# A change to a kernel

A Trainium2 kernel in raw Bass. Each change is traced through the code before it is run; then its result is given, and at the end why.

## The inputs

From the reference program:

~~~python
D_MODEL = 1024
BATCH = 1
SEQ = 128
DEPTH = 1
DEC_BATCH = 1
DEC_SEQ = 512
PAST_LEN = 128
GRID_W = 64
SSD_EXPAND = 2
SSD_D_INNER = SSD_EXPAND * D_MODEL
SSD_HEADDIM = 64
SSD_HEADS = SSD_D_INNER // SSD_HEADDIM
SSD_GROUPS = 8
D_STATE = 128
CONV_W = 5
CHUNK = 128
XBC_DIM = SSD_D_INNER + 2 * SSD_GROUPS * D_STATE
N_HEADS = 16
N_KV_HEADS = 4
HEAD_DIM = D_MODEL // N_HEADS
Q_BLOCK = 128
ROPE_THETA = 10000.0
N_KEYS = 128
N_EXPERTS = N_KEYS * N_KEYS
PEER_HEADS = 8
PEER_TOPK = 16
PEER_DQ = 256
TOK_BLOCK = 128
EPS = 1e-6
IN_SIZES = (SSD_D_INNER, XBC_DIM, SSD_HEADS, SSD_HEADS, N_HEADS * HEAD_DIM,
            N_KV_HEADS * HEAD_DIM, N_KV_HEADS * HEAD_DIM, D_MODEL, D_MODEL)
IN_DIM = SSD_D_INNER + XBC_DIM + 2 * SSD_HEADS + N_HEADS * HEAD_DIM + 2 * N_KV_HEADS * HEAD_DIM + 2 * D_MODEL
kernel_name = "hybrid_ssd_gqa_peer_diffusion_step"
~~~

The reference program's inputs, by name, type and shape:

~~~text
x_prompt: float32 [1, 128, 1024]
x_sample: float32 [1, 512, 1024]
cache_k: float32 [1, 1, 128, 4, 64]
cache_v: float32 [1, 1, 128, 4, 64]
state_ssm_fwd: float32 [1, 1, 32, 64, 128]
state_ssm_bwd: float32 [1, 1, 32, 64, 128]
c: float32 [1, 1024]
c_ctx: float32 [1024]
w_ada: float32 [1, 1024, 6144]
b_ada: float32 [1, 6144]
norm1_w: float32 [1, 1024]
norm2_w: float32 [1, 1024]
w_in: float32 [1, 1024, 9792]
conv_w: float32 [1, 5, 4096]
conv_b: float32 [1, 4096]
a_log_f: float32 [1, 32]
a_log_b: float32 [1, 32]
dt_bias_f: float32 [1, 32]
dt_bias_b: float32 [1, 32]
d_skip: float32 [1, 32]
ssd_norm_w: float32 [1, 2048]
w_ssd_out: float32 [1, 2048, 1024]
q_norm_w: float32 [1, 64]
k_norm_w: float32 [1, 64]
w_attn_out: float32 [1, 1024, 1024]
w_o: float32 [1, 1024, 1024]
w_pq: float32 [1, 1024, 2048]
peer_keys: float32 [1, 8, 2, 128, 128]
peer_u: float32 [1, 16384, 1024]
peer_v: float32 [1, 16384, 1024]
final_norm_w: float32 [1024]
~~~

## The kernel

This version passes the check below. Parts that the changes do not touch are left out, as marked.

~~~python
from contextlib import ExitStack
import concourse.bass as bass
from concourse import mybir
F32 = mybir.dt.float32
F32R = mybir.dt.float32r
U32 = mybir.dt.uint32
BF16 = mybir.dt.bfloat16
ALU = mybir.AluOpType
ACT = mybir.ActivationFunctionType
AX = mybir.AxisListType
P = 128
D = 1024
KD = D // P
T = 640
NT = T // P
TH = T // 2
EPS = 1e-6
UC = 256
# ... lines 19 to 21 left out
NH, NKV, HD = 16, 4, 64
# ... lines 23 to 34 left out
N_TOK = 6
# ... lines 36 to 47 left out
U_TOK = 0
U_SSD = U_TOK + N_TOK
# ... lines 50 to 60 left out
class Stream:
    def __init__(self, nc, K):
        self.nc, self.K = nc, K
    def load(self, sp, n, slot):
        K = self.K
# ... lines 66 to 69 left out
    def hi(self, act, n, slot, tensor_through=True):
        K = self.K
        act.wait_ge(K.w_loaded[slot], (n - slot + 2) * 8)
        if tensor_through:
            act.wait_ge(K.hilo_free, n + 1)
        self.nc.scalar.activation(K.whi[slot][:, :], K.raw[slot][:, :], ACT.Copy).then_inc(K.w_hi_done, 1)
    def lo(self, dve, n, slot):
        K = self.K
        dve.wait_ge(K.w_hi_done, n + 1)
        self.nc.vector.tensor_tensor(K.wlo[slot][:, :], K.raw[slot][:, :], K.whi[slot][:, :].bitcast(F32),
                                     ALU.subtract).then_inc(K.w_lo_done, 1)
    def ready(self, pe, n):
        pe.wait_ge(self.K.w_lo_done, n + 1)
def mm3(nc, out, lhs, rhs, first, last):
    (lh, ll), (rh, rl) = lhs, rhs
    nc.tensor.matmul(out, lh, rh, start=first, stop=False)
    nc.tensor.matmul(out, lh, rl, start=False, stop=False)
    return nc.tensor.matmul(out, ll, rh, start=False, stop=last)
def phase_modulate(nc, K, ctx):
    S = Stream(nc, K)
    sem = K.phase_semaphores(ctx)
    sb = lambda n, s, d=F32: ctx.enter_context(nc.sbuf_tensor(n, s, d))
    qt, kt = K.QT[:, :, :].rearrange("p k t -> p (k t)"), K.KT[:, :, :].rearrange("p k t -> p (k t)")
    ada = ([K.raw[0], K.raw[1], qt[:, 0:8 * UC], qt[:, 8 * UC:16 * UC], kt[:, 0:8 * UC]]
# ... lines 94 to 100 stand in the diff
    rstd = sb("rstd", [P, NT])
    b_col = sb("b_col", [P, 48])
# ... lines 103 to 112 stand in the diff
    sq_done = sem("m_sq"); ms_done = sem("m_ms"); rt_done = sem("m_rt"); rstd_done = sem("m_rstd")
    xn_done = sem("m_xn"); xT_done = sem("m_xT"); xT_ev = sem("m_xT_ev"); dt_mm = sem("m_dt_mm"); dt_ev = sem("m_dt_ev"); hf_done = sem("m_hf"); hhi_done = sem("m_hhi"); hlo_done = sem("m_hlo")
    dtw_in = sem("m_dtw_in"); dtw_hi = sem("m_dtw_hi"); dtw_lo = sem("m_dtw_lo")
    row_done = sem("m_row_done"); col_done = sem("m_col"); modc_done = sem("m_modc"); scale_done = sem("m_scale")
    block = K.block
    @block.sync
    def _(sp):
        K.enter(sp)
        sp.dma_start(cT[:, :, :], K.c_cols).then_inc(c_in, 16)
        sp.dma_start(xt[:, :, :], K.x.rearrange("(t p) d -> p t d", p=P)).then_inc(x_in, 16)
        for u in range(8):
            sp.dma_start(ada[u][:, :], K.w_ada[u]).then_inc(ada_in[u], 16)
        sp.dma_start(dtw[:, :], K.w_dt).then_inc(dtw_in, 16)
        sp.wait_ge(ada_used, 1)
# ... lines 127 to 131 left out
    def _(pool):
        K.enter(pool)
        nc.gpsimd.memset(K.ident[:, :], 0.0).then_inc(zeroed, 1)
        nc.gpsimd.memset(K.ones[:, :], 1.0).then_inc(zeroed, 1)
# ... lines 136 to 138 left out
        nc.gpsimd.affine_select(out=K.tri_le[:, :], in_=K.ones[:, :], compare_op=ALU.is_ge, fill=0.0, base=0,
                                pattern=[[1, P]], channel_multiplier=-1).then_inc(iota_done, 1)
        nc.gpsimd.affine_select(out=K.tri_gt[:, :], in_=K.ones[:, :], compare_op=ALU.is_gt, fill=0.0, base=0,
                                pattern=[[-1, P]], channel_multiplier=1).then_inc(iota_done, 1)
        nc.gpsimd.affine_select(out=K.tri_ge[:, :], in_=K.ones[:, :], compare_op=ALU.is_ge, fill=0.0, base=0,
                                pattern=[[-1, P]], channel_multiplier=1).then_inc(iota_done, 1)
        nc.gpsimd.affine_select(out=K.tri_lt[:, :], in_=K.ones[:, :], compare_op=ALU.is_gt, fill=0.0, base=0,
                                pattern=[[1, P]], channel_multiplier=-1).then_inc(iota_done, 1)
        nc.gpsimd.iota(K.iota[:, :], pattern=[[1, P]], base=0, channel_multiplier=0,
                       allow_small_or_imprecise_dtypes=True).then_inc(iota_done, 1)
        K.leave(pool)
    @block.scalar
    def _(act):
# ... lines 152 to 157 left out
        for t in range(NT):
            if t:
                act.wait_ge(sq_done, t)
            nc.scalar.activation(sq, xt[:, t, :], ACT.Square, accum_out=ssq[:, t:t + 1]).then_inc(sq_done, 1)
        act.wait_ge(ms_done, 1)
        nc.scalar.activation(rstd[:, :], ssq[:, :], ACT.Sqrt).then_inc(rt_done, 1)
        for t in range(NT):
            for h in range(2):
                act.wait_ge(xT_done, 2 * t + h + 1)
                nc.scalar.activation(xT[:, 4 * h:4 * h + 4, t * P:(t + 1) * P], ps_x[t % 3][h][:, :, :], ACT.Copy).then_inc(xT_ev, 1)
# ... lines 168 to 185 stand in the diff
        K.enter(dve)
        def split(kd):
            dve.wait_ge(hf_done, 2 * kd + 2)
            nc.vector.tensor_copy(K.hT[0][:, kd, :], xT[:, kd, :]).then_inc(hhi_done, 1)
            dve.wait_ge(hhi_done, kd + 1)
            nc.vector.tensor_tensor(K.hT[1][:, kd, :], xT[:, kd, :], K.hT[0][:, kd, :].bitcast(F32), ALU.subtract).then_inc(hlo_done, 1)
        nc.vector.memset(ps_row[:, :], 0.0).then_inc(row_zero, 1)
        dve.wait_ge(sq_done, NT)
        nc.vector.tensor_scalar(ssq[:, :], ssq[:, :], 1.0 / D, EPS, ALU.mult, ALU.add).then_inc(ms_done, 1)
# ... lines 195 to 197 left out
        for t in range(NT):
            nc.vector.tensor_scalar(xt[:, t, :], xt[:, t, :], rstd[:, t:t + 1], None, ALU.mult).then_inc(xn_done, 1)
        dve.wait_ge(small, 32)
        dve.wait_ge(col_done, 1)
        for b in range(2):
            nc.vector.tensor_tensor(modc[:, 8 * b:8 * b + 8, :].rearrange("p (j h) c -> p j h c", h=2),
                                    ps_col[:, 2 * b:2 * b + 2, :].rearrange("p h (j x) -> p j h x", j=4)[:, :, :, 0:2],
                                    b_col[:, 8 * b:8 * b + 8].rearrange("p (j h) -> p j h", h=2).unsqueeze(3).to_broadcast([P, 4, 2, 2]),
                                    ALU.add).then_inc(modc_done, 1)
        dve.wait_ge(modc_done, 2)
        nc.vector.tensor_copy(K.add1[:, :, :], modc[:, 0:8, :]).then_inc(scale_done, 1)
        nc.vector.tensor_scalar(K.mul1[:, :, :], modc[:, 8:16, :], 1.0, None, ALU.add).then_inc(scale_done, 1)
        dve.wait_ge(scale_done, 2)
# ... lines 211 to 222 stand in the diff
        pe.sem_inc(K.hilo_free, 2)
        def transposes(t):
            pe.wait_ge(xn_done, t + 1)
            for h in range(2):
                if t >= 3:
                    pe.wait_ge(xT_ev, 2 * (t - 3) + h + 1)
                for k in range(4):
                    kd = 4 * h + k
                    mm = nc.tensor.transpose(ps_x[t % 3][h][:, k, :], xt[:, t, kd * P:(kd + 1) * P], K.ident[:, :])
                mm.then_inc(xT_done, 1)
# ... lines 233 to 236 left out
        pe.wait_ge(row_zero, 1)
        for b in range(2):
            for j in range(4):
                pe.wait_ge(ada_in[4 * b + j], 16)
            for k in range(KD):
                for j in range(4):
                    mm = nc.tensor.matmul(ps_row[32 * j:32 * j + 2, b * UC:(b + 1) * UC], K.silu_c[:, k, :],
                                          ada[4 * b + j][:, k * UC:(k + 1) * UC], start=(k == 0), stop=(k == KD - 1))
            pe.drain().then_inc(ada_used, 1)
        pe.wait_ge(row_done, 1)
# ... lines 247 to 262 stand in the diff
    sem = K.phase_semaphores(ctx)
    sb = lambda n, s, d=F32: ctx.enter_context(nc.sbuf_tensor(n, s, d))
# ... lines 265 to 275 stand in the diff
    xdt = sb("xdt", [P, NT, 64]); ax = sb("ax", [P, NT, 64]); ex = sb("ex", [P, NT, 64])
# ... lines 277 to 288 left out
    ada_in = [sem(f"t_ada_in{j}") for j in range(4)]; ada_used = sem("t_ada_used")
    row_zero = sem("t_row_zero"); row_ev = sem("t_row_ev"); grow_done = sem("t_grow")
    mm_done = sem("t_mm"); sq_done = sem("t_sq"); ms_done = sem("t_ms"); rt_done = sem("t_rt"); x_read = sem("t_x_read")
    v_done = sem("t_v"); src_done = sem("t_src"); ck_done = sem("t_ck"); k0_done = sem("t_k0"); tr_done = sem("t_tr"); tr_ev = sem("t_tr_ev")
    modc_done = sem("t_modc"); scale_done = sem("t_scale")
    dt_mm = sem("t_dt_mm"); chain = sem("t_chain"); ex_done = sem("t_ex"); ax_done = sem("t_ax")
    na_done = sem("t_na"); dtA_done = sem("t_dtA"); cum_mm = sem("t_cum_mm"); cum_exp = sem("t_cum_exp")
    k_out = sem("t_k_out"); v_out = sem("t_v_out"); g_out = sem("t_g_out")
    bc = lambda ap: ap.partition_broadcast(P).rearrange("p o h -> p (o h)")
# ... lines 298 to 304 stand in the diff
            n = NT * (2 * i + 1) + AT[t]
            if n < NT * N_TOK:
                follows.setdefault((n // NT, n % NT), []).append(chunk(i, t))
            else:
                tail.append(chunk(i, t))
    ORDER = [g for u in range(N_TOK) for t in range(NT) for g in follows.get((u, t), [])] + tail
    turn = {g: n for n, g in enumerate(ORDER)}
    block = K.block
    @block.sync
    def _(sp):
        K.enter(sp)
# ... lines 316 to 323 stand in the diff
        sp.dma_start(nega[:, 32:64], bc(K.a_log_b)).then_inc(par_in, 16)
        sp.dma_start(wq[:, :], bc(K.q_norm_w)).then_inc(nrm_in, 16)
# ... lines 326 to 332 stand in the diff
        sp.wait_ge(brow_zero, 1)
        for j in range(4):
            for i, part in enumerate((2, 5)):
                sp.dma_start(b_row[32 * j:32 * j + 2, i * UC:(i + 1) * UC],
                             K.b_ada[:, part * D + j * UC:part * D + (j + 1) * UC].partition_broadcast(2).rearrange("a o d -> a (o d)")).then_inc(brow_in, 16)
        S.load(sp, 3, 1)
        ada_load(1)
# ... lines 340 to 348 left out
        sp.wait_ge(v_done, 1)
        sp.dma_start(K.out_new_v, K.vals[:, 0, :]).then_inc(v_out, 16)
        sp.wait_ge(grow_done, 1)
        for j in range(4):
            for i in range(2):
                sp.dma_start(K.gates[0:2, i * D + j * UC:i * D + (j + 1) * UC], b_row[32 * j:32 * j + 2, i * UC:(i + 1) * UC]).then_inc(g_out, 16)
# ... lines 355 to 358 left out
        K.leave(sp)
# ... lines 360 to 365 stand in the diff
            for f in range(2):
# ... lines 367 to 373 left out
    def _(act):
        K.enter(act)
        def square(i, t):
            act.wait_ge(mm_done, NT * i + t + 1)
            n = (QH if i < 2 else KH) * HD
            nc.scalar.activation(sq[t % 2][:, 0:n], ps[t][:, 0:n], ACT.Square).then_inc(sq_done, 1)
            if i == 2:
                nc.scalar.activation(K.vals[:, t, :], ps[t][:, n:2 * UC], ACT.Copy).then_inc(v_done, 1)
# ... lines 382 to 386 left out
        def evacuate(g):
# ... lines 388 to 391 left out
            else:
                i, t = (g - 1) // NT, (g - 1) % NT
                cols = slice(t * P, (t + 1) * P)
                out = K.QT[:, 4 * i:4 * i + 4, cols] if i < 2 else K.KT[:, :, cols]
            nc.scalar.activation(out, ps_t[n % 2][:, :, :], ACT.Copy).then_inc(tr_ev, 1)
        act.wait_ge(par_in, 64)
# ... lines 398 to 409 stand in the diff
            if i == 0:
# ... lines 411 to 414 left out
            square(i, 3)
# ... lines 416 to 428 stand in the diff
            for t in range(2, NT):
                evacuate(chunk(i, t))
            if i < PAIRS - 1:
                S.hi(act, 2 * i + 4, 0)
        K.leave(act)
    @block.vector
    def _(dve):
# ... lines 436 to 442 left out
        def normed(i, t):
# ... lines 444 to 452 left out
            if i == 2:
                dve.wait_ge(v_done, t + 1)
            nc.vector.tensor_tensor(heads(x), heads(ps[t][:, 0:n * HD]), s.unsqueeze(2).to_broadcast([P, n, HD]),
                                    ALU.mult).then_inc(x_read, 1)
            dve.wait_ge(x_read, c + 1)
            if turn[g] >= 3 and g >= 4:
                dve.wait_ge(tr_done, turn[g - 3] + 1)
            kd = o[:, :].rearrange("p (h c d) -> p h c d", h=KH, c=2)
            if t == 0:
# ... lines 462 to 464 left out
                else:
# ... lines 466 to 468 left out
                    nc.vector.tensor_copy(kd[:, :, 1, :], heads(kn0[:, :])).then_inc(src_done, 1)
# ... lines 470 to 475 left out
            qo = (o[:, :] if i < 2 else kd[:, :, 0, :]).rearrange("p (h a f d) -> p h a f d" if i < 2 else "p h (a f d) -> p h a f d", a=2, f=2, d=16)
            for f, (j, op) in enumerate(((0, ALU.subtract), (1, ALU.add))):
                link(nc.vector.tensor_tensor(t1[:, 0:n], a, tab(0, j), ALU.mult))
                link(nc.vector.tensor_tensor(t2[:, 0:n], b, tab(1, 1 - j), ALU.mult))
                last = nc.vector.tensor_tensor(qo[:, :, :, f, :], t1[:, 0:n], t2[:, 0:n], op)
                if f == 0 or i == 2:
                    link(last)
                else:
# ... lines 484 to 489 stand in the diff
        dve.wait_ge(par_in, 64)
        dve.wait_ge(dt_mm, 1)
# ... lines 492 to 498 stand in the diff
        link(nc.vector.tensor_tensor(sr[:, :, :], ex[:, :, :], pl[:, :, :], ALU.mult))
# ... lines 500 to 505 left out
        dve.wait_ge(na_done, 1)
# ... lines 507 to 522 stand in the diff
                dve.wait_ge(tr_done, turn[COLS] + 1)
                for b in range(2):
                    nc.vector.tensor_tensor(modc[:, 8 * b:8 * b + 8, :].rearrange("p (j h) c -> p j h c", h=2),
                                            ps_t[turn[COLS] % 2][:, 2 * b:2 * b + 2, :].rearrange("p h (j x) -> p j h x", j=4)[:, :, :, 0:2],
                                            b_col[:, 24 + 8 * b:32 + 8 * b].rearrange("p (j h) -> p j h", h=2).unsqueeze(3).to_broadcast([P, 4, 2, 2]),
                                            ALU.add).then_inc(modc_done, 1)
                dve.wait_ge(modc_done, 2)
# ... lines 530 to 537 left out
        dve.wait_ge(ada_used, 4)
        nc.vector.tensor_tensor(b_row[:, :], ps_row[:, :], b_row[:, :], ALU.add).then_inc(grow_done, 1)
        K.leave(dve)
    @block.tensor
    def _(pe):
        K.enter(pe)
        def rows(b):
            for j in range(4):
                pe.wait_ge(ada_in[j], 16 * (b + 1))
            for kd in range(KD):
                for j in range(4):
                    nc.tensor.matmul(ps_row[32 * j:32 * j + 2, b % 2 * UC:(b % 2 + 1) * UC], K.silu_c[:, kd, :],
                                     ada[j][:, kd * UC:(kd + 1) * UC], start=(kd == 0), stop=(kd == KD - 1))
            pe.drain().then_inc(ada_used, 1)
        def transposes(g):
# ... lines 553 to 561 left out
            for j in range(4):
                if g == 0:
                    src = ckd[:, j, :, :].rearrange("p c d -> p (c d)")
                else:
# ... lines 566 to 576 stand in the diff
                for kd in range(KD):
                    mm = mm3(nc, ps[t][:, s * UC:(s + 1) * UC], (K.hT[0][:, kd, tc], K.hT[1][:, kd, tc]),
                             (wh[:, kd, :], wl[:, kd, :]), kd == 0, kd == KD - 1)
                if s == 1:
                    mm.then_inc(mm_done, 1)
                if t == NT - 1:
# ... lines 583 to 601 stand in the diff
        unit(3)
        pe.wait_ge(row_ev, 1)
        rows(2)
        unit(4)
# ... lines 606 to 611 stand in the diff
    S = Stream(nc, K)
    sem = K.phase_semaphores(ctx)
    sb = lambda n, s, d=F32: ctx.enter_context(nc.sbuf_tensor(n, s, d))
    SCALE = float(HD) ** -0.5
    STEPS = [(hp, qt) for hp in range(NH // 2) for qt in range(1, NT)]
    PARTS = [(hp, half) for hp in range(NH // 2) for half in range(2)]
    BEGIN = {4 * hp + 2 * half: i for i, (hp, half) in enumerate(PARTS)}
    END = {4 * hp + 2 * half + 1: i for i, (hp, half) in enumerate(PARTS)}
    J = len(STEPS)
# ... lines 621 to 626 left out
    part_of = lambda j: 2 * STEPS[j][0] + (STEPS[j][1] > 2)
    first = lambda j: STEPS[j][1] == 1
    prob = [sb(f"a_p{i}", [P, 2, KW]) for i in range(2)]; prob0 = sb("a_pfirst", [P, 2, P])
    PT = [sb(f"a_pT{i}", [P, 2, NT, 2 * P]) for i in range(2)]; PT0 = sb("a_pTfirst", [P, 2, P])
    nb = sb("a_nb", [P, J, 2, 2]); nmax = sb("a_nmax", [P, J, 2, 2]); sm = sb("a_sum", [P, J, 2, 2]); rc = sb("a_rc", [P, J, 2, 2])
    ps_s = ctx.enter_context(nc.psum_tensor("a_ps", [P, 2, 2 * 512], F32))
    ps_t = ctx.enter_context(nc.psum_tensor("a_pst", [P, 4, P], F32))
    ps_o = ctx.enter_context(nc.psum_tensor("a_pso", [P, 512], F32))
    sc_done = sem("a_sc"); mx_done = sem("a_mx"); nb_done = sem("a_nb"); exp_done = sem("a_exp"); rc_done = sem("a_rc")
    pn_done = sem("a_pn"); pT_done = sem("a_pT"); ptev = sem("a_ptev"); pv_done = sem("a_pv"); oev = sem("a_oev")
# ... lines 637 to 643 stand in the diff
        sp.wait_ge(silu_done, g + 1)
        sp.dma_start(K.xc_dram[g], xc[g % 2][:, :, :].rearrange("p m t -> p (m t)")).then_inc(xc_out[g % 2], 16)
# ... lines 646 to 660 left out
    def _(pool):
        K.enter(pool)
        nc.gpsimd.memset(cin[:, :, :], 0.0).then_inc(zero, 1)
        K.clear_previous(pool)
# ... lines 665 to 671 stand in the diff
                pe.wait_ge(exp_done, 2 * j)
            def score(e, at, n, q_tile, key):
                rows = slice(64 * e, 64 * e + 64)
                return nc.tensor.matmul(ps_s[:, e, at:at + n], K.QT[rows, hp, q_tile * P:(q_tile + 1) * P],
                                        K.KT[rows, hp // 2, key:key + n], start=True, stop=True)
            for e in range(2):
                score(e, 0, 512, qt, P)
            if first(j):
# ... lines 680 to 695 left out
        def pv(i):
            hp, half = PARTS[i]
            kv = slice((hp // 2) * HD, (hp // 2 + 1) * HD)
            rows = [slice(64 * e, 64 * e + 64) for e in range(2)]
# ... lines 700 to 708 left out
        def piece(p):
            m, half = p // 2, p % 2
            u = m // 2
            if p % 4 == 0:
                S.ready(pe, U_SSD + u)
            if half == 0 and m:
                pe.wait_ge(cin_done, m)
            wh, wl = (x[u % 2][:, :].rearrange("p (k c) -> p k c", k=KD) for x in (K.whi, K.wlo))
            ah, al = K.hT
            cols = slice((m % 2) * P, (m % 2 + 1) * P)
            for k in range(4 * half, 4 * half + 4):
                for lhs, rhs, f, l in ((wh, ah, k == 0, False), (wh, al, False, False), (wl, ah, False, k == KD - 1)):
                    for h in range(2):
# ... lines 722 to 737 stand in the diff
        K.leave(pe)
    @block.vector
    def _(dve):
# ... lines 741 to 780 left out
        for j in range(J + 2):
            if j - 2 in END and j < J + 1:
                output(END[j - 2])
            if j < J:
                maxima(j)
            if 1 <= j < J:
                for w in range(TAPS[0]):
                    convolve(j - 1, w)
# ... lines 789 to 794 stand in the diff
                for w in range(TAPS[0], CW):
# ... lines 796 to 799 left out
        K.last_output = lambda dve: output(len(PARTS) - 1)
        K.last_convolution = last_convolution
        K.leave(dve)
    @block.scalar
    def _(act):
# ... lines 805 to 816 left out
        def evacuate(j, e):
# ... lines 818 to 826 left out
            nc.scalar.activation(PT[i % 2][:, e, 4, at:at + P], last_turn, ACT.Copy).then_inc(ptev, 1)
# ... lines 828 to 852 left out
        K.last_silu = lambda act: silu(GROUPS - 1)
        K.leave(act)
    K.last_store, K.xc_out = (lambda sp: store_xc(sp, GROUPS - 1)), xc_out
    K.all_sums, K.outputs_copied = pv_done, oev
def phase_attn_out(nc, K, ctx):
    S = Stream(nc, K)
    sem = K.phase_semaphores(ctx)
    sb = lambda n, s, d=F32: ctx.enter_context(nc.sbuf_tensor(n, s, d))
    oT = [sb(f"g_oT{i}", [P, KD, T], F32R) for i in range(2)]
    yb = [sb(f"g_yb{i}", [P, 4, TH]) for i in range(2)]
    ps = [[ctx.enter_context(nc.psum_tensor(f"g_ps{s}{i}", [P, TH], F32)) for i in range(4)] for s in range(2)]
# ... lines 864 to 884 left out
    def _(pe):
        K.enter(pe)
        for i in range(N_AT):
# ... lines 888 to 891 left out
            wh, wl = (x[s][:, :].rearrange("p (k c) -> p k c", k=KD) for x in (K.whi, K.wlo))
# ... lines 893 to 937 left out
    K.yb_evicted, K.yb_out = ev_done, out_done
def phase_ssd(nc, K, ctx):
    S = Stream(nc, K)
    sem = K.phase_semaphores(ctx)
    sb = lambda n, s, d=F32: ctx.enter_context(nc.sbuf_tensor(n, s, d))
    pb = lambda n, s: ctx.enter_context(nc.psum_tensor(n, s, F32))
    XW = HPG * HP
    STEPS = GROUPS * NT
# ... lines 946 to 983 left out
    PIECES = [(u, i) for u in range(N_ZG) for i in range(NT if u % 2 == 0 else 4)]
    def pieces_by(q):
        last = len(PIECES) - 4
# ... lines 987 to 1118 left out
    def _(pe):
# ... lines 1120 to 1169 left out
        def piece(u, i):
            s = u % 2
            if i == 0:
                S.ready(pe, U_ZG + u)
            wh, wl = (x[s][:, :].rearrange("p (k c) -> p k c", k=KD) for x in (K.whi, K.wlo))
            if s == 0:
                n, tc = u // 2 * NT + i, slice(i * P, (i + 1) * P)
                if n:
                    pe.wait_ge(z_copied, n)
                for k in range(KD):
                    mm = mm3(nc, ps_z[:, :], (K.hT[0][:, k, tc], K.hT[1][:, k, tc]), (wh[:, k, :], wl[:, k, :]),
                             k == 0, k == KD - 1)
                mm.then_inc(z_mm, 1)
            else:
                m, half = i // 2, i % 2
                n = u // 2 * 2 + m
                if half == 0 and n:
                    pe.wait_ge(g_copied, n)
                cols = slice(m * P, (m + 1) * P)
                for k in range(4 * half, 4 * half + 4):
                    for lhs, rhs, first, last in ((wh, K.hT[0], k == 0, False), (wh, K.hT[1], False, False),
                                                  (wl, K.hT[0], False, k == KD - 1)):
                        for h in range(2):
                            mm = nc.tensor.matmul(ps_g[:, h, 0:TH], lhs[:, k, cols], rhs[:, k, h * TH:(h + 1) * TH],
                                                  start=first, stop=last)
                if half:
                    mm.then_inc(g_mm, 1)
# ... lines 1197 to 1370 left out
def phase_ssd_out(nc, K, ctx):
    S = Stream(nc, K)
    sem = K.phase_semaphores(ctx)
    sb = lambda n, s, d=F32: ctx.enter_context(nc.sbuf_tensor(n, s, d))
# ... lines 1375 to 1378 left out
    K.merged_hi_last = sb("o_mhl", [P, 2, T], F32R)
# ... lines 1380 to 1385 left out
    K.merged_hi = sb("o_mh", [P, 6, T], F32R)
    ps = [[ctx.enter_context(nc.psum_tensor(f"o_ps{s}{i}", [P, 512], F32)) for i in range(4)] for s in range(2)]
# ... lines 1388 to 1405 left out
    def _(sp):
        K.enter(sp)
        def rows(g):
            if g >= 3:
                sp.wait_ge(tr_done, 4 * (g - 2))
            sp.dma_start(y[g % 3][:, :, :], K.y_dram[:, g * GW:(g + 1) * GW].rearrange("(t p) c -> p t c", p=P)).then_inc(y_in[g % 3], 16)
# ... lines 1412 to 1585 left out
    K.all_products, K.merged_split = mm_done, ml
def phase_mix_out(nc, K, ctx):
    S = Stream(nc, K)
    sem = K.phase_semaphores(ctx)
    sb = lambda n, s, d=F32: ctx.enter_context(nc.sbuf_tensor(n, s, d))
# ... lines 1591 to 1600 left out
    ps = [ctx.enter_context(nc.psum_tensor(f"x_ps{t}", [P, 2 * UC], F32)) for t in range(NT)]
    ps_x = [ctx.enter_context(nc.psum_tensor(f"x_px{i}", [P, 4, P], F32)) for i in range(3)]
# ... lines 1603 to 1628 left out
    def _(pe):
# ... lines 1630 to 1639 left out
        for n in range(U_O, U_PQ):
            i, s = (n - U_O) // 2, n % 2
            S.ready(pe, n)
            wh, wl = (w[s][:, :].rearrange("p (k c) -> p k c", k=KD) for w in (K.whi, K.wlo))
# ... lines 1644 to 1667 left out
    def _(act):
# ... lines 1669 to 1677 left out
        def modulated(t):
            for h in range(2):
                n = half(t, h)
                act.wait_ge(tr_done, n + 1)
                for k in range(4):
                    kd = 4 * h + k
# ... lines 1684 to 1743 left out
def phase_route(nc, K, ctx):
    S = Stream(nc, K)
    sem = K.phase_semaphores(ctx)
    sb = lambda n, s, d=F32: ctx.enter_context(nc.sbuf_tensor(n, s, d))
# ... lines 1748 to 1764 left out
    ps_S = ctx.enter_context(nc.psum_tensor("r_psS", [P, 2, TS], F32))
    ps_D = [ctx.enter_context(nc.psum_tensor(f"r_psD{m}", [P, TD], F32)) for m in range(2)]
    ps = [ps_S[:, 0, :], ps_D[0][:, :], ps_S[:, 1, :], ps_D[1][:, :]]
    ps_k = [ctx.enter_context(nc.psum_tensor(f"r_pk{i}", [P, 2, 2, NKEYS], F32)) for i in range(3)]
    ps_u = [ctx.enter_context(nc.psum_tensor(f"r_pu{m}", [P, TD], F32)) for m in range(2)]
    ps_t = ps_u[1][:, :].rearrange("p (r c) -> p r c", r=3)
# ... lines 1771 to 1794 left out
    def _(pool):
        K.enter(pool)
        for h in range(LOOKED_UP):
# ... lines 1798 to 1805 left out
            pair = found.rearrange("p (c t) n -> p c t n", c=2)
# ... lines 1807 to 1812 left out
    def _(pe):
        K.enter(pe)
        def queries(h, s):
# ... lines 1816 to 1818 left out
            wh, wl = (w[s][:, :].rearrange("p (k c) -> p k c", k=KD) for w in (K.whi, K.wlo))
# ... lines 1820 to 1922 left out
    def _(dve):
# ... lines 1924 to 1972 left out
        def look_up(h):
# ... lines 1974 to 1980 left out
            pair = found.rearrange("p (c t) n -> p c t n", c=2)
# ... lines 1982 to 2002 left out
def phase_gates(nc, K, ctx):
    sem = K.phase_semaphores(ctx)
    sb = lambda n, s, d=F32: ctx.enter_context(nc.sbuf_tensor(n, s, d))
    TB, Q, HOT = 64, 8, 3
    STEPS, BLOCKS = TB // Q, TD // TB
# ... lines 2008 to 2014 left out
    ps = [[ctx.enter_context(nc.psum_tensor(f"e_ps{u}{i}", [P, Q // 2, P], F32)) for i in range(2)] for u in range(2)]
    ps_iota = ctx.enter_context(nc.psum_tensor("e_iota", [P, P], F32))
    iota_done = sem("e_iota_done"); id_done = sem("e_id"); row_mm = sem("e_row_mm"); row_done = sem("e_row")
    hot_done = sem("e_hot"); weighted = sem("e_weighted"); mm_done = sem("e_mm"); ev_done = sem("e_ev")
    out = K.g_out
    K.ae_in = sem("p_ae_in"); K.ve_in = [sem("p_ve_in0"), sem("p_ve_in1")]
    K.gate_products, K.gates_copied, K.rows_copied, K.last_gates = mm_done, ev_done, row_done, stage[(BLOCKS - 1) % 2]
    block = K.block
    @block.sync
    def _(sp):
# ... lines 2025 to 2031 left out
        for b in range(G_PAIRED):
            sp.wait_ge(ev_done, 2 * STEPS * (b + 1))
            rows = K.g_pairs[:, :, b].rearrange("n j i t -> j n (i t)")
# ... lines 2035 to 2060 left out
    def _(pe):
        K.enter(pe)
        def rows(t):
            if t:
                pe.wait_ge(row_done, 2 * t)
            for k in range(KD):
                o = ps_h[k // 4][:, k % 4, :]
                nc.tensor.matmul(o, K.h2S[0][:, k, t * P:(t + 1) * P], identr[:, :], start=True, stop=False)
                mm = nc.tensor.matmul(o, K.h2S[1][:, k, t * P:(t + 1) * P], identr[:, :], start=False, stop=True)
            mm.then_inc(row_mm, 1)
# ... lines 2071 to 2102 left out
def phase_experts(nc, K, ctx):
    sem = K.phase_semaphores(ctx)
    sb = lambda n, s, d=F32: ctx.enter_context(nc.sbuf_tensor(n, s, d))
    TB = 64
    CYCLE, LEAD = 6, 4
    PART = (0, 3, 6, 8, 10, 12)
    R = N_PLAIN
    early_of = lambda r: ((r - LEAD) // CYCLE, (r - LEAD) % CYCLE) if LEAD <= r < R - LEAD else None
    COUNT = [4 if early_of(r) is None else (5, 5, 5, 4, 5, 4)[early_of(r)[1]] for r in range(R)]
# ... lines 2112 to 2228 left out
    def _(pe):
        K.enter(pe)
        def hidden(r):
            slot = slot_of(u_unit(r))
            pe.wait_ge(K.w_lo_done, u_unit(r) + 1)
            wh, wl = (x[slot][:, :].rearrange("p (k c) -> p k c", k=KD) for x in (K.whi, K.wlo))
# ... lines 2235 to 2243 left out
        def output(r):
# ... lines 2245 to 2247 left out
            first, last = r == 0, r == R - 1
# ... lines 2249 to 2328 left out
    def _(dve):
# ... lines 2330 to 2338 left out
        def gated(n, a):
            dve.wait_ge(g_in[n % 2], 32 * (n // 2 + 1))
            for c in range(2):
                rows = a[:, c, :].rearrange("p (b t) -> p b t", t=TB)
# ... lines 2343 to 2374 left out
        for r in range(R):
            first = COUNT[r] - 2
# ... lines 2377 to 2447 left out
def run_phase(nc, K, phase, begins=True, ends=True):
    if begins:
        K.new_ctx, K.new_sems, K.phases_left = ExitStack(), [], K.phases_run
        K.phases_run += 1
    phases_left, sem_ctx, sems = K.phases_left, K.new_ctx, K.new_sems
    def phase_semaphores(ctx):
        def sem(name):
            sems.append(sem_ctx.enter_context(nc.semaphore(name)))
            return sems[-1]
        return sem
    def clear_previous(pool):
        if begins:
            for s in K.previous_sems:
                pool.sem_clear(s)
    def enter(engine):
        if begins and phases_left:
            engine.wait_ge(K.left, 5 * phases_left)
    def leave(engine):
        if ends:
            engine.drain().then_inc(K.left, 1)
    K.phase_semaphores, K.clear_previous, K.enter, K.leave = phase_semaphores, clear_previous, enter, leave
    with ExitStack() as ctx:
        phase(nc, K, ctx)
    if ends:
        K.previous_ctx.close()
        K.previous_ctx, K.previous_sems = K.new_ctx, K.new_sems
def build(nc, K):
    ctx = ExitStack()
    with ctx:
        sb = lambda n, s, d=F32: ctx.enter_context(nc.sbuf_tensor(n, s, d))
        sem = lambda n: ctx.enter_context(nc.semaphore(n))
        K.raw = [sb(f"w_raw{i}", [P, 8 * UC]) for i in range(2)]
        K.whi = [sb(f"w_hi{i}", [P, 8 * UC], F32R) for i in range(2)]
        K.wlo = [sb(f"w_lo{i}", [P, 8 * UC], F32R) for i in range(2)]
        K.w_loaded = [sem("w_loaded0"), sem("w_loaded1")]
        K.previous_ctx, K.previous_sems = ExitStack(), []
        K.left, K.phases_run = sem("phases_left"), 0
        K.block = ctx.enter_context(nc.Block())
        K.w_hi_done, K.w_lo_done, K.hilo_free = (sem(n) for n in ("w_hi_done", "w_lo_done", "hilo_free"))
        K.ident, K.ones, K.iota = sb("ident", [P, P]), sb("ones", [P, P]), sb("iota", [P, P])
        K.tri_le, K.tri_gt, K.tri_ge, K.tri_lt = (sb(n, [P, P]) for n in ("tri_le", "tri_gt", "tri_ge", "tri_lt"))
        K.mul1, K.add1, K.mul2, K.add2 = (sb(n, [P, KD, 2]) for n in ("mul1", "add1", "mul2", "add2"))
        K.silu_c = sb("silu_c", [P, KD, 2])
        K.ssq = sb("ssd_ssq", [P, NT, GROUPS])
        K.dt, K.dtA = sb("dt", [P, NT, 64]), sb("dtA", [P, NT, 64])
        K.decay = sb("decay", [P, 6, NT * HEADS])
        with ExitStack() as h_ctx:
            K.hT = [h_ctx.enter_context(nc.sbuf_tensor(f"hT{i}", [P, KD, T], F32R)) for i in range(2)]
            with ExitStack() as o:
                K.QT = o.enter_context(nc.sbuf_tensor("QT", [P, KD, T], F32))
# ... lines 2498 to 2505 stand in the diff
        K.so_free = sem("so_free")
        with ExitStack() as m:
            K.merged = m.enter_context(nc.sbuf_tensor("merged", [P, KD, T], F32))
        K.merged_lo = sb("merged_lo", [P, KD, T], F32R)
        with ExitStack() as yc:
            K.yT = [yc.enter_context(nc.sbuf_tensor(f"yT{i}", [P, DI // P, T], F32R)) for i in range(2)]
            run_phase(nc, K, phase_ssd_out, ends=False)
        K.h2D = [sb(f"h2D{i}", [P, KD, TD], F32R) for i in range(2)]
        flat = K.merged[:, :, :].rearrange("p k t -> p (k t)")
        K.hrow, K.ysum = (flat[:, i * NTS * D:(i + 1) * NTS * D].rearrange("p (t d) -> p t d", t=NTS) for i in range(2))
        K.sidx, K.sgate = (flat[:, 4 * D + i * NTS * SLOTS:4 * D + (i + 1) * NTS * SLOTS].bitcast(d).rearrange("p (t s) -> p t s", t=NTS)
                           for i, d in enumerate((U32, F32)))
        K.g_out = [sem("g_out0"), sem("g_out1")]
        K.gathered = [sem(f"gathered{b}") for b in range(RING)]
# ... lines 2520 to 2529 left out
        run_phase(nc, K, phase_experts, begins=False)
# ... lines 2531 to 2534 left out
def kernel(**inputs):
# ... lines 2536 to 2541 left out
    z, xs, bc, cc, dtw, qkv, ga, gb = np.split(w_in, [2048, 4096, 5120, 6144, 6208, 7744, 8768], axis=1)
# ... lines 2543 to 2581 left out
    K = Shared()
# ... lines 2583 to 2590 left out
        setattr(K, name, nc.dram_tensor(name, shape, F32, kind="Internal").ap())
# ... lines 2592 to 2597 left out
~~~

## The check

Each version is built for the chip and then run in the instruction-level simulator with its race detector on. The run must end, and the outputs must be finite and agree with the reference within bounds. A version can fail by a data race, a semaphore race, a deadlock, NaN or inf, wrong values, a read of memory that it has not written, or a refusal by the build. The simulator fills memory that was never written with NaN and refuses most reads of bytes that still belong to an earlier tile.

## Change 1, to the kernel above

~~~diff
--- before.py
+++ after.py
@@ -94,7 +94,6 @@
            + [sb(f"m_ada{i}", [P, 8 * UC]) for i in range(3)])
     dtw = sb("m_dtw", [P, KD * 64])
     cT = sb("cT", [P, KD, 2])
-    xt = sb("xt", [P, NT, D])
     xT = sb("xT", [P, KD, T])
     sq = xT[:, :, :].rearrange("p k t -> p (k t)")[:, 0:D]
     ssq = sb("ssq", [P, NT])
@@ -103,10 +102,14 @@
     n1 = sb("n1", [P, KD])
     row = sb("m_row", [P, 2 * UC])
     modc = sb("modc", [P, 16, 2])
+    with ExitStack() as x_ctx:
+        xt = x_ctx.enter_context(nc.sbuf_tensor("xt", [P, NT, D], F32))
+    dtwh, dtwl = sb("m_dtwh", [P, KD * 64], F32R), sb("m_dtwl", [P, KD * 64], F32R)
     dtT = K.decay[:, :, :].rearrange("p r x -> p (r x)")
-    ps_row = ctx.enter_context(nc.psum_tensor("ps_row", [P, 2 * UC], F32))
-    ps_col = ctx.enter_context(nc.psum_tensor("ps_col", [P, 4, P], F32))
-    ps_x = [[ctx.enter_context(nc.psum_tensor(f"ps_x{b}{i}", [P, 4, P], F32)) for i in range(2)] for b in range(3)]
+    quarters = lambda bank: bank[:, :].rearrange("p (a c) -> p a c", a=4)
+    ps_row, ps_col = K.bank[5], quarters(K.bank[6])
+    ps_x = [[quarters(K.bank[b]) for b in pair] for pair in ((0, 1), (2, 3), (4, 7))]
+    ps_dt = [K.bank[6], K.bank[7]]
     small = sem("m_small"); c_in = sem("m_c_in"); x_in = sem("m_x_in")
     ada_in = [sem(f"m_ada_in{u}") for u in range(8)]; ada_used = sem("m_ada_used"); row_zero = sem("m_row_zero")
     silu_done = sem("m_silu"); ident_done = sem("m_ident"); iota_done = sem("m_iota"); zeroed = sem("m_zeroed")
@@ -168,18 +171,19 @@
         act.wait_ge(ada_used, 2)
         nc.scalar.activation(row[:, :], ps_row[:, :], ACT.Copy).then_inc(row_done, 1)
         act.wait_ge(dtw_in, 16)
-        nc.scalar.activation(K.whi[1][:, 0:KD * 64], dtw[:, :], ACT.Copy).then_inc(dtw_hi, 1)
+        act.wait_ge(xT_done, 2 * NT)
+        nc.scalar.activation(dtwh[:, :], dtw[:, :], ACT.Copy).then_inc(dtw_hi, 1)
+        S.hi(act, 0, 0)
         act.wait_ge(xT_ev, 2 * NT)
         act.wait_ge(scale_done, 4)
         for kd in range(KD):
             for g, cols in ((group(0), slice(0, P)), (group(1), slice(P, T))):
                 nc.scalar.activation(xT[:, kd, cols], xT[:, kd, cols], ACT.Identity, scale=K.mul1[:, kd, g:g + 1],
                                      bias=K.add1[:, kd, g:g + 1]).then_inc(hf_done, 1)
-            if kd == 3:
-                S.hi(act, 0, 0)
+        S.hi(act, 1, 1)
         act.wait_ge(dt_mm, 1)
         for h in range(2):
-            nc.scalar.activation(dtT[0:64, h * TH:(h + 1) * TH], ps_x[0][h][:, :, :].rearrange("p a c -> p (a c)")[0:64, 0:TH], ACT.Copy).then_inc(dt_ev, 1)
+            nc.scalar.activation(dtT[0:64, h * TH:(h + 1) * TH], ps_dt[h][0:64, 0:TH], ACT.Copy).then_inc(dt_ev, 1)
         K.leave(act)
     @block.vector
     def _(dve):
@@ -211,12 +215,14 @@
         for g in range(2):
             nc.vector.tensor_tensor(K.mul1[:, :, g], K.mul1[:, :, g], n1[:, :], ALU.mult).then_inc(scale_done, 1)
         dve.wait_ge(dtw_hi, 1)
-        nc.vector.tensor_tensor(K.wlo[1][:, 0:KD * 64], dtw[:, :], K.whi[1][:, 0:KD * 64].bitcast(F32), ALU.subtract).then_inc(dtw_lo, 1)
+        nc.vector.tensor_tensor(dtwl[:, :], dtw[:, :], dtwh[:, :].bitcast(F32), ALU.subtract).then_inc(dtw_lo, 1)
+        S.lo(dve, 0, 0)
         for kd in range(KD):
             split(kd)
-            if kd == 6:
-                S.lo(dve, 0, 0)
+        S.lo(dve, 1, 1)
         K.leave(dve)
+    K.x_turned, K.ada_taken, K.steps_split, K.steps_moved, K.lows_done = xT_done, ada_used, dtw_lo, dt_ev, hlo_done
+    K.steps_mm, K.masks_made = dt_mm, iota_done
     @block.tensor
     def _(pe):
         K.enter(pe)
@@ -247,16 +253,23 @@
         for c in range(4):
             mm = nc.tensor.transpose(ps_col[:, c, :], row[:, c * P:(c + 1) * P], K.ident[:, :])
         mm.then_inc(col_done, 1)
-        dtwh, dtwl = (x[1][:, 0:KD * 64].rearrange("p (k c) -> p k c", k=KD) for x in (K.whi, K.wlo))
+        dth, dtl = (x[:, :].rearrange("p (k c) -> p k c", k=KD) for x in (dtwh, dtwl))
         pe.wait_ge(dtw_lo, 1)
         pe.wait_ge(xT_ev, 2 * NT)
+        pe.wait_ge(modc_done, 2)
+        S.ready(pe, 0)
+        wh, wl = (x[0][:, :].rearrange("p (k c) -> p k c", k=KD) for x in (K.whi, K.wlo))
         for kd in range(KD):
             pe.wait_ge(hlo_done, kd + 1)
-            for lhs, rhs, first, last in ((dtwh, K.hT[0], kd == 0, False), (dtwh, K.hT[1], False, False), (dtwl, K.hT[0], False, kd == KD - 1)):
+            for lhs, rhs, first, last in ((dth, K.hT[0], kd == 0, False), (dth, K.hT[1], False, False), (dtl, K.hT[0], False, kd == KD - 1)):
                 for h in range(2):
-                    mm = nc.tensor.matmul(ps_x[0][h][:, :, :].rearrange("p a c -> p (a c)")[0:64, 0:TH], lhs[:, kd, :],
-                                          rhs[:, kd, h * TH:(h + 1) * TH], start=first, stop=last)
-        mm.then_inc(dt_mm, 1)
+                    mm = nc.tensor.matmul(ps_dt[h][0:64, 0:TH], lhs[:, kd, :], rhs[:, kd, h * TH:(h + 1) * TH], start=first, stop=last)
+            if kd == KD - 1:
+                mm.then_inc(dt_mm, 1)
+            for t in range(NT):
+                tc = slice(t * P, (t + 1) * P)
+                mm3(nc, K.bank[t][:, 0:UC], (K.hT[0][:, kd, tc], K.hT[1][:, kd, tc]), (wh[:, kd, :], wl[:, kd, :]), kd == 0, kd == KD - 1)
+        pe.drain().then_inc(K.hilo_free, 1)
         K.leave(pe)
 def phase_tokens(nc, K, ctx):
     S = Stream(nc, K)
@@ -265,11 +278,10 @@
     PAIRS = N_TOK // 2
     QH, KH = 8, NKV
     PARTS = (3, 4, 2, 5)
-    ps = [ctx.enter_context(nc.psum_tensor(f"t_ps{t}", [P, 2 * UC], F32)) for t in range(NT)]
-    ps_row = ctx.enter_context(nc.psum_tensor("t_row", [P, 2 * UC], F32))
+    ps, ps_row = K.bank[0:NT], K.bank[NT]
     dtT = K.decay[:, :, :].rearrange("p r x -> p (r x)")
-    ps_dt = ps_row[:, 0:NT * 64].rearrange("p (t c) -> p t c", t=NT)
-    ps_t = [ctx.enter_context(nc.psum_tensor(f"t_pt{i}", [P, 4, P], F32)) for i in range(2)]
+    ps_dt = K.bank[7][:, 0:NT * 64].rearrange("p (t c) -> p t c", t=NT)
+    ps_t = [K.bank[NT + 1 + i][:, :].rearrange("p (a c) -> p a c", a=4) for i in range(2)]
     ps_cum = [ps_t[i][:, :, :].rearrange("p a c -> p (a c)")[:, 0:3 * NT * HEADS].rearrange("p (r x) -> p r x", r=3) for i in range(2)]
     ada = [sb(f"t_ada{j}", [P, KD * UC]) for j in range(4)]
     bias = sb("dt_bias", [P, 64]); nega = sb("nega", [P, 64])
@@ -298,7 +310,7 @@
     chunk = lambda i, t: 1 + NT * i + t
     COLS = 1 + NT * PAIRS
     AT = (4, 5, 7, 8, 9)
-    follows = {(1, 0): [0], (2, 1): [COLS]}
+    follows = {(1, NT - 1): [0], (2, 1): [COLS]}
     tail = []
     for i in range(PAIRS):
         for t in range(NT):
@@ -316,8 +328,15 @@
         def ada_load(b):
             if b:
                 sp.wait_ge(ada_used, b)
+            else:
+                sp.wait_ge(K.ada_taken, 2)
             for j in range(4):
+                if b == 0 and j == 3:
+                    sp.wait_ge(K.steps_split, 1)
+                    sp.wait_ge(K.lows_done, 3)
                 sp.dma_start(ada[j][:, :], K.w_ada[4 * PARTS[b] + j]).then_inc(ada_in[j], 16)
+        ada_load(0)
+        sp.wait_ge(K.lows_done, KD)
         sp.dma_start(bias[:, 0:32], bc(K.dt_bias_f)).then_inc(par_in, 16)
         sp.dma_start(bias[:, 32:64], bc(K.dt_bias_b)).then_inc(par_in, 16)
         sp.dma_start(nega[:, 0:32], bc(K.a_log_f)).then_inc(par_in, 16)
@@ -326,7 +345,6 @@
         sp.dma_start(wk[:, :], bc(K.k_norm_w)).then_inc(nrm_in, 16)
         sp.dma_start(cs[:, :, :, :], K.rope).then_inc(nrm_in, 16)
         sp.dma_start(ck[:, :], K.cache_k).then_inc(ck_in, 16)
-        ada_load(0)
         sp.dma_start(K.vals[:, NT, :], K.cache_v).then_inc(cv_in, 16)
         sp.dma_start(b_col[:, :], K.b_ada_cols).then_inc(small, 16)
         sp.dma_start(n2[:, :], K.norm2_cols).then_inc(small, 16)
@@ -360,6 +378,7 @@
     @block.gpsimd
     def _(pool):
         K.enter(pool)
+        pool.wait_ge(K.x_turned, 2 * NT)
         nc.gpsimd.memset(b_row[:, :], 0.0).then_inc(brow_zero, 1)
         pool.wait_ge(nrm_in, 48)
         for n, w in enumerate((wq, wk)):
@@ -398,12 +417,10 @@
         nc.scalar.activation(nega[:, :], nega[:, :], ACT.Exp).then_inc(na_done, 1)
         act.wait_ge(ax_done, 1)
         nc.scalar.activation(ex[:, :, :], ax[:, :, :], ACT.Exp, scale=-1.0).then_inc(ex_done, 1)
-        act.wait_ge(dt_mm, 1)
-        S.hi(act, 1, 1)
+        S.hi(act, 2, 0)
         act.wait_ge(cum_mm, 2)
         for j in range(2):
             nc.scalar.activation(K.decay[:, 3 * j:3 * j + 3, :], ps_cum[j], ACT.Exp).then_inc(cum_exp, 1)
-        S.hi(act, 2, 0)
         for i in range(PAIRS):
             square(i, 0)
             square(i, 1)
@@ -416,13 +433,16 @@
             root(i, 2)
             evacuate(chunk(i, 0))
             square(i, 4)
-            S.hi(act, 2 * i + 3, 1)
+            if i < PAIRS - 1:
+                S.hi(act, 2 * i + 3, 1)
             if i == 0:
                 act.wait_ge(ada_used, 2)
                 nc.scalar.activation(row[:, :], ps_row[:, :], ACT.Copy).then_inc(row_ev, 1)
             root(i, 3)
             evacuate(chunk(i, 1))
             root(i, 4)
+            if i == PAIRS - 1:
+                S.hi(act, U_SSD + 1, 1)
             if i == 0:
                 act.wait_ge(modc_done, 2)
                 act.sem_inc(tr_ev, 1)
@@ -484,6 +504,8 @@
                     last.then_inc(src_done, 1)
             if i == 2:
                 nc.vector.tensor_copy(kd[:, :, 1, :], kd[:, :, 0, :]).then_inc(src_done, 1)
+        nc.vector.memset(ps_row[:, :], 0.0).then_inc(row_zero, 1)
+        dve.wait_ge(K.steps_mm, 1)
         dve.wait_ge(ck_in, 16)
         for c in range(2):
             nc.vector.tensor_copy(ckd[:, :, c, :], heads(ck[:, :])).then_inc(ck_done, 1)
@@ -492,7 +514,6 @@
         b3 = bias[:, :].unsqueeze(1).to_broadcast([P, NT, 64])
         link(nc.vector.tensor_tensor(xdt[:, :, :], ps_dt, b3, ALU.add))
         nc.vector.scalar_tensor_tensor(ax[:, :, :], xdt[:, :, :], -1.0, xdt[:, :, :], ALU.mult, ALU.max).then_inc(ax_done, 1)
-        nc.vector.memset(ps_row[:, :], 0.0).then_inc(row_zero, 1)
         dve.wait_ge(ex_done, 1)
         link(nc.vector.tensor_scalar(s2[:, :, :], ex[:, :, :], 2.0, None, ALU.add))
         link(nc.vector.reciprocal(pl[:, :, :], s2[:, :, :]))
@@ -507,16 +528,16 @@
         link(nc.vector.tensor_scalar(nega[:, :], nega[:, :], -1.0, None, ALU.mult))
         nc.vector.tensor_tensor(K.dtA[:, :, :], K.dt[:, :, :], nega[:, :].unsqueeze(1).to_broadcast([P, NT, 64]),
                                 ALU.mult).then_inc(dtA_done, 1)
-        S.lo(dve, 1, 1)
+        S.lo(dve, 2, 0)
         dve.wait_ge(cum_exp, 2)
         for r, d in ((1, 0), (4, 1)):
             v = K.decay[:, r, :].rearrange("p (c h) -> p c h", c=NT)
             link(nc.vector.tensor_tensor(v, v, K.dt[:, :, d * 32:(d + 1) * 32], ALU.mult))
-        S.lo(dve, 2, 0)
         for i in range(PAIRS):
             for t in range(4):
                 normed(i, t)
-            S.lo(dve, 2 * i + 3, 1)
+            if i < PAIRS - 1:
+                S.lo(dve, 2 * i + 3, 1)
             normed(i, 4)
             if i == 0:
                 dve.wait_ge(small, 32)
@@ -566,11 +587,23 @@
                     src = (row if g == COLS else qr[g % 3])[:, j * P:(j + 1) * P]
                 mm = nc.tensor.transpose(ps_t[n % 2][:, j, :], src, K.ident[:, :])
             mm.then_inc(tr_done, 1)
+        def first_piece():
+            S.ready(pe, U_SSD)
+            pe.wait_ge(x_read, NT * (PAIRS - 1) + 2)
+            pe.wait_ge(v_done, 2)
+            wh, wl = (x[0][:, :].rearrange("p (k c) -> p k c", k=KD)[:, :, 0:P] for x in (K.whi, K.wlo))
+            for k in range(KD // 2):
+                for lhs, rhs, first in ((wh, K.hT[0], k == 0), (wh, K.hT[1], False), (wl, K.hT[0], False)):
+                    for h in range(2):
+                        nc.tensor.matmul(ps[h][:, 0:TH], lhs[:, k, :], rhs[:, k, h * TH:(h + 1) * TH], start=first, stop=False)
         def unit(u):
             i, s = u // 2, u % 2
             S.ready(pe, u)
             wh, wl = (x[s][:, :].rearrange("p (k c) -> p k c", k=KD) for x in (K.whi, K.wlo))
             for t in range(NT):
+                if u == 1 and t == NT - 1:
+                    sums()
+                    pe.wait_ge(cum_exp, 2)
                 if s == 0 and i:
                     pe.wait_ge(x_read, NT * (i - 1) + t + 1)
                 tc = slice(t * P, (t + 1) * P)
@@ -583,19 +616,20 @@
                     pe.drain().then_inc(K.hilo_free, 1)
                 for g in follows.get((u, t), []):
                     transposes(g)
+        def sums():
+            pe.wait_ge(K.masks_made, 5)
+            pe.wait_ge(dtA_done, 1)
+            for j, tris in enumerate(((K.tri_le, K.tri_gt, K.ones), (K.tri_ge, K.tri_lt, K.ones))):
+                for r, tri in enumerate(tris):
+                    mm = nc.tensor.matmul(ps_cum[j][:, r, :], tri[:, :], K.dtA[:, :, j * 32:(j + 1) * 32],
+                                          start=True, stop=True)
+                mm.then_inc(cum_mm, 1)
+        pe.wait_ge(row_zero, 1)
+        rows(0)
+        pe.wait_ge(K.steps_moved, 2)
         for t in range(NT):
             mm = nc.tensor.transpose(ps_dt[:, t, :], dtT[0:64, t * P:(t + 1) * P], K.ident[0:64, 0:64])
         mm.then_inc(dt_mm, 1)
-        unit(0)
-        pe.wait_ge(dtA_done, 1)
-        for j, tris in enumerate(((K.tri_le, K.tri_gt, K.ones), (K.tri_ge, K.tri_lt, K.ones))):
-            for r, tri in enumerate(tris):
-                mm = nc.tensor.matmul(ps_cum[j][:, r, :], tri[:, :], K.dtA[:, :, j * 32:(j + 1) * 32],
-                                      start=True, stop=True)
-            mm.then_inc(cum_mm, 1)
-        pe.wait_ge(row_zero, 1)
-        rows(0)
-        pe.wait_ge(cum_exp, 2)
         unit(1)
         rows(1)
         unit(2)
@@ -606,6 +640,8 @@
         unit(5)
         rows(3)
         for g in tail:
+            if g == tail[-1]:
+                first_piece()
             transposes(g)
         K.leave(pe)
 def phase_attention(nc, K, ctx):
@@ -637,7 +673,7 @@
     cin = sb("c_in", [P, 2, WI])
     xc = [sb(f"c_xc{i}", [P, 4, WC]) for i in range(2)]
     cw = sb("c_w", [P, 32, CW]); cb = sb("c_b", [P, 32])
-    ps_p = ctx.enter_context(nc.psum_tensor("c_pp", [P, 2, 512], F32))
+    ps_p = K.pieces
     par_in = sem("c_par"); zero = sem("c_zero"); pj_mm = sem("c_pj"); cin_done = sem("c_cin_done"); cv = sem("c_cv")
     conv_done = sem("c_conv"); silu_done = sem("c_silu"); xc_out = [sem("c_out0"), sem("c_out1")]
     def store_xc(sp, g):
@@ -665,7 +701,6 @@
         K.leave(pool)
     @block.tensor
     def _(pe):
-        K.enter(pe)
         def qk(j):
             hp, qt = STEPS[j]
             if j:
@@ -722,16 +757,18 @@
                         mm = nc.tensor.matmul(ps_p[:, h, 0:TH], lhs[:, k, cols], rhs[:, k, h * TH:(h + 1) * TH], start=f, stop=l)
             if half:
                 mm.then_inc(pj_mm, 1)
+        piece(1)
+        K.enter(pe)
         for j in range(J + 1):
             if j < J:
                 qk(j)
             if j:
                 transposes(j - 1, 0)
-            if j < J:
+            if 1 <= j < J:
                 piece(2 * j)
             if j:
                 transposes(j - 1, 1)
-            if j < J:
+            if 1 <= j < J:
                 piece(2 * j + 1)
             if j - 1 in END:
                 pv(END[j - 1])
@@ -789,6 +826,8 @@
             if j < J:
                 normalise(j, 0)
                 normalise(j, 1)
+            if j == 1:
+                S.lo(dve, U_SSD + 1, 1)
             if j in LO_AT and j < J:
                 S.lo(dve, U_SSD + LO_AT[j] + 2, LO_AT[j] % 2)
             if 1 <= j < J:
@@ -2498,8 +2537,12 @@
                 with ExitStack() as kv:
                     K.KT = kv.enter_context(nc.sbuf_tensor("KT", [P, NKV, T + PAST], F32))
                     K.vals = kv.enter_context(nc.sbuf_tensor("vals", [P, NT + 1, NKV * HD], F32))
-                    for phase in (phase_modulate, phase_tokens):
-                        run_phase(nc, K, phase)
+                    K.pieces = kv.enter_context(nc.psum_tensor("c_pp", [P, 2, 512], F32))
+                    with ExitStack() as banks:
+                        K.bank = [K.pieces[:, 0, :], K.pieces[:, 1, :]]
+                        K.bank += [banks.enter_context(nc.psum_tensor(f"t_bank{i}", [P, 2 * UC], F32)) for i in range(2, 8)]
+                        run_phase(nc, K, phase_modulate, ends=False)
+                        run_phase(nc, K, phase_tokens, begins=False)
                     run_phase(nc, K, phase_attention, ends=False)
                 run_phase(nc, K, phase_attn_out, begins=False)
             run_phase(nc, K, phase_ssd)
~~~

### Trace

1. Hunks in order.
 - Modulate allocation: `xt` moves into an `x_ctx` that closes at once; `dtwh`, `dtwl` are allocated next. `ps_row`, `ps_col`, `ps_x`, `ps_dt` become views of `K.bank`.
 - Modulate Act: the dtw high half goes to `dtwh`; `S.hi` for units 0 and 1 runs here.
 - Modulate Vector: `dtwl`, `S.lo` 0 and 1; several semaphores are exported on `K`.
 - Modulate PE: the dt product goes to banks 6, 7, interleaved with unit 0 in banks 0 to 4.
 - Tokens allocation: `ps`, `ps_row`, `ps_t`, `ps_dt` are `K.bank` views. `follows` moves chunk 0 to (1, 4).
 - Tokens Sync and Pool: new waits on modulate semaphores.
 - Tokens Act and Vector: `S.hi`/`S.lo` shift; the row memset moves up; a `steps_mm` wait is added.
 - Tokens PE: `first_piece`, and `sums` inside unit 1; unit 0 is gone.
 - Attention: `ps_p = K.pieces`, `piece(1)` before `K.enter(pe)`, pieces 2 up from j = 1, `S.lo` of unit 7 at j = 1.
 - Build: pieces and banks are allocated; modulate and tokens are joined with `ends=False`/`begins=False`.

2. SBUF offsets in modulate, bytes per partition from the phase base: three `m_ada` 0–24576, `dtw` to 26624, `cT` to 26688, `xT` (20480) to 47168, then the small tiles, `row` and `modc` to about 49608. `xt` follows, 20480 bytes. After `x_ctx` closes, `dtwh` takes about 49608–51656 and `dtwl` up to about 53704, both inside `xt`. Does the dtw split overwrite `xt` while it is still needed? The last readers of `xt` are the ten half-transposes. Act has `act.wait_ge(xT_done, 2 * NT)` = 10 before writing `dtwh`, and Vector writes `dtwl` after `dtw_hi`. Closed. Use of a tensor after its context closes also occurs with `K.merged`, allocated under `m` and viewed later as `flat`.

3. With no `K.leave`/`K.enter` between modulate and tokens, token tiles overlay live modulate tiles. Token `ada[0..2]` occupy 0–24576, exactly the three `m_ada` tiles. `sp.wait_ge(K.ada_taken, 2)` means both `rows` passes drained. `ada[3]` occupies 24576–32768: `dtw`, `cT` and the first 6080 bytes of `xT`. At 2560 bytes per kd, 6080 bytes reach kd 0, 1 and part of 2. The waits are `K.steps_split` ≥ 1, after both `dtw` reads, and `K.lows_done` ≥ 3, after `hlo` of kd 2. The constant fits. `cT` was consumed for silu before any ada product.

4. `bias` and `nega` lie at 32768–33280, inside `xT`; `sp.wait_ge(K.lows_done, KD)` covers every read of `xT`. `xdt`, `ax`, `ex` lie up to 37120 and are written after `par_in`, so after the same wait. The remaining token tiles are allocated in left-out lines 277 to 288, so their offsets cannot be formed. The region at risk is about 49608–53704, which PE reads until `dt_mm`. Vector waits `K.steps_mm` ≥ 1 before `ckd` and everything later. Pool's `b_row` memset waits only for `x_turned`, which is enough if `b_row` lies in the freed `xt` area past about 53704. Sync's later loads and Pool's table writes have no `steps_mm` wait; whether one touches `dtwh` is not printed. This stays an open risk, with no printed line showing overlap.

5. PSUM in modulate. `K.bank` has 2 + 6 = 8 entries, indices 0 to 7. `ps_x` uses (0,1), (2,3), (4,7); row is 5, col is 6. The dt product reuses 6 and 7: 6 needs Vector's `modc` reads finished (`pe.wait_ge(modc_done, 2)`), 7 needs its evacuation at t = 2, which `xT_ev` ≥ 10 covers. Unit 0 in banks 0 to 4 needs the same `xT_ev`. Each accumulation group has its own bank, so a `start` at kd 0 clears no other open group, as the Trainium skill's PSUM page requires (`first_mm` clears the whole bank's bits for the quadrants written).

6. PSUM in tokens. Bank 5: the memset follows `col_done`, which follows `row_done`, the Act read. PE's `rows(0)` waits `row_zero`. Bank 7 as `ps_dt`: PE waits `K.steps_moved` ≥ 2, so Act has read banks 6 and 7. `sums` overwrites 6 and 7 after `dtA_done`, which follows Vector's read of `ps_dt`. `transposes(0)` runs after `cum_exp` ≥ 2. No bank is shared by two engines unordered.

7. Turn order. AT[0] gives n = 5 + 4 = 9, key (1, 4), so that list is [0, 1]. Next (2,0): 2, (2,1): COLS, (2,2): 3. Before, 0 sat at (1,0), giving the same ORDER, so every `turn` is unchanged. For i = 2, n = 29 gives (5, 4); the tail is chunks (2,1) to (2,4).

8. Weight pipeline. PE starts `hilo_free` at 2 and the modulate drain makes 3. `S.hi` of 0, 1, 2 needs 1, 2, 3. Units 1 to 5 raise it to 8; hi 7 needs 8. Order of highs: 0, 1, 2, 3, 4, 5, 6, 7. Lows: 0, 1 in modulate, 2 after `dtA`, then 3 to 6, then 7 in attention. Each `w_lo_done` count keeps its unit. Loads 0 to 2 must be in left-out modulate lines, since Sync's printed token lines reach `S.load(sp, 3, 1)` without them.

9. Is there a cycle around unit 1? At t = 4 PE waits `dtA_done`; Vector reaches it through `par_in`, the token `dt_mm` and `ex_done`. Act gives `ex_done` before `S.hi(act, 2, 0)`, whose count 3 is already met. Act then waits `cum_mm`, which PE gives before waiting `cum_exp`. Vector's `S.lo(dve, 2, 0)` comes after `dtA_done`. No cycle. The masks: four selects plus iota make the 5 awaited.

10. `first_piece` writes banks 0 and 1, which are `K.pieces`. It waits `x_read` ≥ 12 (normed (2,0) and (2,1)) and `v_done` ≥ 2, so Vector and Act have both read those banks. `S.ready(pe, 6)` needs seven lows, indices 0 to 6. It covers k 0 to 3 with columns 0:P and three products each. `piece(1)` has m = 0, half = 1: k 4 to 7, same columns, weight slot 0, never `start`. The group is complete and `pj_mm` reaches 1 as before. It precedes `K.enter(pe)` but only touches banks 0, 1, hT and slot 0, which no token engine writes by then.

11. Attention at j = 2 calls `piece(4)`, which needs lows through 7. Vector supplies low 7 at j = 1 after `normalise(1, ...)`, which needs nothing from PE later than `qk(1)` and `transposes(0, 0)`. Low 8 cannot sensibly precede it, since unit 6 is used until `piece(3)` at j = 1. `LO_AT` itself is left out.

12. Phase counting: only tokens increments `K.left`, by 5; attention has `phases_left` = 1 and waits 5. Modulate and token semaphores share `new_sems` and are cleared together after that wait; `pj_mm` is not in that list. About 36 + 40 plus the attention ones stay below the 256 on the core, of which some are reserved. Attention needs 4 + 1 + 1 banks beside the two pieces: 8. `K.pieces` closes with `kv` before attention-out takes eight. Its set 0 now covers the old piece banks; the waits there are left out.

13. Weighing. The printed overlaps and banks all have a wait that fits. The riskiest new access is the token load of `ada[3]` over `dtw` and live `xT`, closed by `sp.wait_ge(K.lows_done, 3)`. The remaining doubt is a race on `dtwh`/`dtwl` from a tile whose offset is not printed, or on the shifted banks in attention-out. The forecast is a pass.

Verdict before the run: it passes the check (chance of passing: 75 in 100).

### Result

The version passed the check.

## Why change 1 passed

A near version read memory that it had not written, or went out of bounds:

~~~text
RuntimeError: Attempt to read data for psum tensor c_pp (id: 9) accessed memory that's potentially conflicting with
  - t_bank0 (line 2541, 
~~~

From that version to this one:

~~~diff
--- before.py
+++ after.py
@@ -666,5 +666,4 @@
     PT = [sb(f"a_pT{i}", [P, 2, NT, 2 * P]) for i in range(2)]; PT0 = sb("a_pTfirst", [P, 2, P])
     nb = sb("a_nb", [P, J, 2, 2]); nmax = sb("a_nmax", [P, J, 2, 2]); sm = sb("a_sum", [P, J, 2, 2]); rc = sb("a_rc", [P, J, 2, 2])
-    ps_p = ctx.enter_context(nc.psum_tensor("c_pp", [P, 2, 512], F32))
     ps_s = ctx.enter_context(nc.psum_tensor("a_ps", [P, 2, 2 * 512], F32))
     ps_t = ctx.enter_context(nc.psum_tensor("a_pst", [P, 4, P], F32))
@@ -675,4 +674,5 @@
     xc = [sb(f"c_xc{i}", [P, 4, WC]) for i in range(2)]
     cw = sb("c_w", [P, 32, CW]); cb = sb("c_b", [P, 32])
+    ps_p = K.pieces
     par_in = sem("c_par"); zero = sem("c_zero"); pj_mm = sem("c_pj"); cin_done = sem("c_cin_done"); cv = sem("c_cv")
     conv_done = sem("c_conv"); silu_done = sem("c_silu"); xc_out = [sem("c_out0"), sem("c_out1")]
@@ -2538,6 +2538,8 @@
                     K.KT = kv.enter_context(nc.sbuf_tensor("KT", [P, NKV, T + PAST], F32))
                     K.vals = kv.enter_context(nc.sbuf_tensor("vals", [P, NT + 1, NKV * HD], F32))
+                    K.pieces = kv.enter_context(nc.psum_tensor("c_pp", [P, 2, 512], F32))
                     with ExitStack() as banks:
-                        K.bank = [banks.enter_context(nc.psum_tensor(f"t_bank{i}", [P, 2 * UC], F32)) for i in range(8)]
+                        K.bank = [K.pieces[:, 0, :], K.pieces[:, 1, :]]
+                        K.bank += [banks.enter_context(nc.psum_tensor(f"t_bank{i}", [P, 2 * UC], F32)) for i in range(2, 8)]
                         run_phase(nc, K, phase_modulate, ends=False)
                         run_phase(nc, K, phase_tokens, begins=False)
~~~

The riskiest point is the piece group that is split over two phases. `first_piece` opens it during the tokens phase in `ps[h][:, 0:TH]`, that is `K.bank[0]` and `K.bank[1]`, for k 0 to 3 with `stop=False`. `piece(1)` adds k 4 to 7 into `ps_p` without a start, and the attention phase then reads the sum as `ps_p` (its reading lines are left out).

It holds because both names are one tensor: `K.pieces` is allocated as `c_pp` under `kv`, `K.bank = [K.pieces[:, 0, :], K.pieces[:, 1, :]]`, and `ps_p = K.pieces`. The tensor outlives `banks`, so no ownership changes between the halves. Before the first write, `pe.wait_ge(x_read, NT * (PAIRS - 1) + 2)` (12) and `pe.wait_ge(v_done, 2)` free both banks from their token readers.

In the near version `c_pp` was a fresh tensor of the attention phase, and banks 0 and 1 were `t_bank0` and `t_bank1`. Its run refused a read of `c_pp` whose bytes still belonged to `t_bank0`. The message names that pair; that the bytes were the half written by `first_piece` is likely. The deciding rule, that the simulator refuses most reads of bytes that still belong to an earlier tile, comes from the check's statement and the message.

The trace in hindsight. The forecast was right. Step 10 decided it: "writes banks 0 and 1, which are `K.pieces`", with waits 12 and 2 that recount correctly. It did not mention that one tensor name is what allows the read, which is what the near version lacked.

Step 5's "Each accumulation group has its own bank" holds for the dt product and unit 0, but not for the ada rows: their four groups are open together in bank 5, and they are safe because each writes its own 32-partition quadrant. Step 8 on the loads of units 0 to 2, step 4 on token tiles over `dtwh`/`dtwl`, step 11 on `LO_AT` and step 12 on attention-out's waits rested on left-out lines. The pass settles steps 4, 8, 11 and 12 for the simulator only; the chip was not run.

To carry over. When an accumulation group is begun in one phase and finished or read in the next, check that both phases reach the PSUM bytes through one tensor that stays allocated across the boundary, as well as that earlier readers of the bank are waited for.
